# A change to a kernel

A Trainium2 kernel in Tile for eight cores. Each change is traced through the code before it is run; then its result is given, and at the end why.

## The inputs

From the reference program:

~~~python
D_MODEL = 1024
BATCH = 1
SEQ = 512
DEPTH = 1
CTX_LEN = 256
GRID_W = 64
CHUNK = 64
EPS = 1e-6
RET_HEADS = 4
RET_DK = 256
RET_DV = 512
RET_QK = RET_HEADS * RET_DK
RET_V = RET_HEADS * RET_DV
ROPE_THETA = 10000.0
ROPE_FREQS = RET_DK // 4
SSD_INNER = 2 * D_MODEL
SSD_HEADDIM = 64
SSD_HEADS = SSD_INNER // SSD_HEADDIM
SSD_GROUPS = 8
SSD_HPG = SSD_HEADS // SSD_GROUPS
SSD_STATE = 128
SSD_BC = SSD_GROUPS * SSD_STATE
SSD_CONV_W = 5
SSD_CONV_DIM = SSD_INNER + 2 * SSD_BC
SSD_NORM_GROUP = SSD_INNER // SSD_GROUPS
N_BRANCH = 2
IN_SIZES = (RET_QK, RET_QK, RET_V, RET_V, SSD_INNER, SSD_CONV_DIM, 2 * SSD_HEADS, N_BRANCH * D_MODEL)
IN_OFFSETS = tuple(int(o) for o in np.cumsum(IN_SIZES)[:-1])
IN_DIM = int(sum(IN_SIZES))
kernel_name = 'hybrid_retention_ssd_dit_layer'
_first_inputs = setup_float32
~~~

The reference program's inputs, by name, type and shape, before any split over the cores:

~~~text
x: bfloat16 [1, 512, 1024]
c: bfloat16 [1, 1024]
ctx: bfloat16 [1, 256, 1024]
c_ctx: bfloat16 [1024]
w_mod: bfloat16 [1, 1024, 3072]
b_mod: bfloat16 [1, 3072]
norm_pre_w: bfloat16 [1, 1024]
norm_post_w: bfloat16 [1, 1024]
w_in: bfloat16 [1, 1024, 14400]
ret_decay: bfloat16 [1, 2, 4]
ret_gn_w: bfloat16 [1, 2048]
ssd_conv_w: bfloat16 [1, 5, 4096]
ssd_conv_b: bfloat16 [1, 4096]
ssd_dt_bias: bfloat16 [1, 2, 32]
ssd_a_log: bfloat16 [1, 2, 32]
ssd_D: bfloat16 [1, 32]
ssd_norm_w: bfloat16 [1, 2048]
w_ret_o: bfloat16 [1, 2048, 1024]
w_ssd_o: bfloat16 [1, 2048, 1024]
w_out: bfloat16 [1, 1024, 1024]
~~~

## The kernel

This version passes the check below.

~~~python
import numpy as np
import ml_dtypes
import concourse.bass as bass
import concourse.tile as tile
from concourse import mybir
from concourse.kernels.custom_comms.mesh import (
    tile_mesh_allgather_device,
    tile_mesh_alltoall_device,
)
A8 = ("core_a", "core_b", "hbm")
GROUPS = [list(range(8))]
BF = mybir.dt.bfloat16
F32 = mybir.dt.float32
AF = mybir.ActivationFunctionType
ALU = mybir.AluOpType
EPS = 1e-6
def input_shard_spec():
    return {
        "w_mod": (None, None, A8),
        "b_mod": (None, A8),
        "ret_decay": (None, None, ("core_a", "core_b")),
        "ret_gn_w": (None, A8),
        "ssd_dt_bias": (None, None, A8),
        "ssd_a_log": (None, None, A8),
        "ssd_D": (None, A8),
        "ssd_norm_w": (None, A8),
    }
def rope_tables():
    t = np.arange(512)
    inv = 10000.0 ** (-np.arange(64, dtype=np.float64) / 64)
    ang = np.concatenate(
        [np.outer(inv, t // 64), np.outer(inv, t % 64)], axis=0
    )
    return np.concatenate([np.cos(ang), np.sin(ang)], axis=1).astype(ml_dtypes.bfloat16)
def kernel(tc, ins, outs):
    nc = tc.nc
    V, S, G, T, SP = nc.vector, nc.scalar, nc.gpsimd, nc.tensor, nc.sync
    out = outs[0]
    rope_dram = nc.inline_tensor(rope_tables(), name="rope_table")
    pid = nc.partition_id()
    head = pid // 2
    with tc.sbuf_pool(name="sb", bufs=1) as sb, tc.psum_pool(
        name="ps", bufs=1
    ) as pp:
        def sbt(shape, dt, name, bufs=1, tag=None):
            return sb.tile(shape, dt, name=name, tag=tag or name, bufs=bufs)
        def pst(name, dt=F32, cols=512):
            return pp.tile([128, cols], dt, name=name, tag="pj", bufs=5)
        def psx(name, dt=F32, cols=512):
            return pp.tile([128, cols], dt, name=name, tag="px", bufs=3)
        loads = {}
        def gate(load, *after):
            for a in after:
                tc.add_manual_dep(load.ins, a.ins.name, mybir.DependencyInfo(mybir.DependencyClass.Sync, mybir.DependencyReason.DATA), reason="load order")
            return load
        E = mybir.EngineType
        order = tc.manual_schedule(engines={E.PE, E.Activation, E.DVE, E.SP})
        order.__enter__()
        rowsa = sbt([16, 128], BF, "rowsa")
        rowsb = sbt([11, 128], BF, "rowsb")
        rowsc = sbt([12, 128], BF, "rowsc")
        wmod = sbt([128, 8, 384], BF, "wmod", tag="w2")
        xl = sbt([128, 4, 1024], BF, "xl", tag="w0")
        xc = sbt([128, 2, 1024], BF, "xc", tag="zg")
        cwb = sbt([6, 4096], BF, "cwb", tag="w3")
        bcb = sbt([128, 22], BF, "bcb")
        wx = sbt([128, 8, 512], BF, "wx", tag="w1")
        wv = sbt([128, 8, 264], BF, "wv")
        wdt = sbt([128, 8, 64], BF, "wdt")
        xlv = ins["x"][0].rearrange("(a p) d -> p a d", p=128)
        xcv = ins["ctx"][0].rearrange("(a p) d -> p a d", p=128)
        win = ins["w_in"][0].rearrange("(k p) n -> p k n", p=128)
        SP.dma_start(out=rowsa[0:8, :], in_=ins["c"].rearrange("o (a p) -> (o a) p", p=128))
        S.dma_start(out=rowsa[8:16, :], in_=ins["c_ctx"].rearrange("(a p) -> a p", p=128))
        wm1 = SP.dma_start(out=wmod[:], in_=ins["w_mod"][0].rearrange("(k p) n -> p k n", p=128))
        S.dma_start(out=rowsb[0:3, :], in_=ins["b_mod"].rearrange("o (b p) -> (o b) p", p=128))
        SP.dma_start(out=xl[:, 0, :], in_=xlv[:, 0, :])
        S.dma_start(out=rowsb[3:11, :], in_=ins["norm_pre_w"].rearrange("o (a p) -> (o a) p", p=128))
        SP.dma_start(out=xl[:, 1, :], in_=xlv[:, 1, :])
        S.dma_start(out=xl[:, 2, :], in_=xlv[:, 2, :])
        SP.dma_start(out=xl[:, 3, :], in_=xlv[:, 3, :])
        onesf = sbt([128, 128], F32, "onesf")
        V.memset(onesf[:], 1.0)
        idf = sbt([128, 128], F32, "idf")
        warm = sbt([128, 1], F32, "warm")
        S.activation(warm[:], onesf[:, 0:1], AF.Tanh)
        def sel(o, op, sign):
            G.affine_select(out=o[:], in_=onesf[:], pattern=[[-sign, 128]], compare_op=op, fill=0.0, base=0, channel_multiplier=sign)
        sel(idf, ALU.is_equal, 1)
        onesb = sbt([128, 512], BF, "onesb", tag="qkraw0")
        V.memset(onesb[:], 1.0)
        ident = sbt([128, 128], BF, "ident")
        V.tensor_copy(ident[:], idf[:])
        negh = sbt([128, 8], F32, "negh")
        V.memset(negh[:], -0.5)
        epsc = sbt([128, 2], F32, "epsc")
        V.memset(epsc[:, 0:1], EPS)
        V.memset(epsc[:, 1:2], 4 * EPS)
        G.dma_start(out=cwb[0:5, :], in_=ins["ssd_conv_w"][0])
        G.dma_start(out=cwb[5:6, :], in_=ins["ssd_conv_b"][:, :])
        ssq = sbt([128, 2, 6], F32, "ssq")
        sqj = sbt([128, 512], BF, "sqj", tag="ssrc")
        sqj2 = sbt([128, 512], BF, "sqj2", tag="srcv")
        rst = sbt([128, 6], F32, "rst")
        diag = sbt([128, 6, 128], BF, "diag")
        hl = sbt([128, 8, 512], BF, "hl")
        hc = sbt([128, 8, 256], BF, "hc")
        scl = sbt([128, 8, 2], F32, "scl")
        def rows_sq(t):
            src = xl[:, t, :] if t < 4 else xc[:, t - 4, :]
            S.activation(sqj[:], src[:, 0:512], AF.Square, accum_out=ssq[:, 0, t : t + 1])
            V.scalar_tensor_tensor(sqj2[:], src[:, 512:1024], 1.0, src[:, 512:1024], ALU.mult, ALU.mult, accum_out=ssq[:, 1, t : t + 1])
        def rows_pow(a, n):
            V.tensor_tensor(ssq[:, 0, a : a + n], ssq[:, 0, a : a + n], ssq[:, 1, a : a + n], ALU.add)
            S.activation(rst[:, a : a + n], ssq[:, 0, a : a + n], AF.Sqrt, bias=epsc[:, 0:1], scale=1.0 / 1024)
            V.reciprocal(rst[:, a : a + n], rst[:, a : a + n])
        def rows_diag(a, n):
            for t in range(a, a + n):
                V.tensor_scalar(diag[:, t, :], ident[:], rst[:, t : t + 1], None, ALU.mult)
        def htr(d, src, n, o):
            p = psx("phl", F32, 128 * n)
            for t in range(n):
                T.matmul(p[:, 128 * t : 128 * t + 128], src[:, t, 128 * d : 128 * d + 128], diag[:, o + t, :], start=True, stop=True)
            return p
        def hev(d, p, dst, c):
            if d % 2 == 0:
                V.tensor_scalar(dst[:, d, :], p[:], scl[:, d, c : c + 1], modv[:, d, c : c + 1], ALU.mult, ALU.add)
            else:
                S.activation(dst[:, d, :], p[:], AF.Identity, bias=modv[:, d, c : c + 1], scale=scl[:, d, c : c + 1])
        pr1 = psx("pr1", BF, 64)
        T.transpose(pr1[:, 0:16], rowsa[:], ident[0:16, 0:16])
        scb = sbt([128, 2, 8], BF, "scb")
        th = sbt([128, 16], F32, "th")
        S.activation(th[:], pr1[:, 0:16], AF.Tanh, scale=0.5)
        S.activation(warm[:], epsc[:, 0:1], AF.Sqrt)
        V.scalar_tensor_tensor(scb[:].rearrange("p a b -> p (a b)"), th[:], 1.0, pr1[:, 0:16], ALU.add, ALU.mult)
        warmp = pst("warmp")
        def warm_pe(n):
            for i in range(n):
                T.matmul(warmp[:], onesb[:, 0:128], onesb[:], start=True, stop=True)
        warm_pe(5)
        pm = psx("pm", F32, 8)
        for b in range(3):
            for k in range(8):
                T.matmul(pm[:, 2 * b : 2 * b + 2], wmod[:, k, 128 * b : 128 * b + 128], scb[:, :, k], start=(k == 0), stop=(k == 7))
        pr1b = psx("pr1b", BF, 64)
        T.transpose(pr1b[:, 0:11], rowsb[:], ident[0:11, 0:11])
        v1b = sbt([128, 11], F32, "v1b")
        V.tensor_copy(v1b[:], pr1b[:, 0:11])
        mods = sbt([128, 3, 2], F32, "mods")
        warm_pe(11)
        modi = V.scalar_tensor_tensor(mods[:], pm[:, 0:6].rearrange("p (a b) -> p a b", b=2), 0.5, v1b[:, 0:3].unsqueeze(2).to_broadcast([128, 3, 2]), ALU.mult, ALU.add)
        moda = sbt([128, 8, 6], F32, "moda")
        tile_mesh_allgather_device(tc, moda[:], mods[:].rearrange("p a b -> p (a b)"), "R p f -> S p R f", replica_groups=GROUPS, stream="mod")
        modv = moda[:].rearrange("p r (b c) -> p (r b) c", c=2)
        lastsend = [modi]
        modtrig = tc.last_collective.last_trigger
        queue = []
        def load(o, i, depth=2):
            d = SP.dma_start(out=o, in_=i)
            if len(queue) < depth:
                gate(d, lastsend[0])
            else:
                gate(d, queue[-depth])
            queue.append(d)
        for t in range(2):
            gate(SP.dma_start(out=xc[:, t, :], in_=xcv[:, t, :]), wm1)
        load(wx[:, :, 0:256], win[:, :, bass.ds(pid * 256 + 8192, 256)], 4)
        load(wx[:, :, 256:384], win[:, :, bass.ds(pid * 128 + 10240, 128)], 4)
        load(wx[:, :, 384:512], win[:, :, bass.ds(pid * 128 + 11264, 128)], 4)
        SP.dma_start(out=bcb[:, 0:8], in_=ins["ssd_dt_bias"].rearrange("o a b -> (o a b)").partition_broadcast(128))
        SP.dma_start(out=bcb[:, 8:16], in_=ins["ssd_a_log"].rearrange("o a b -> (o a b)").partition_broadcast(128))
        load(wdt[:], win[:, :, 12288:12352], 4)
        load(wv[:, :, 0:256], win[:, :, bass.ds(pid * 256 + 2048, 256)], 4)
        SP.dma_start(out=bcb[:, 16:20], in_=ins["ssd_D"].rearrange("o a -> (o a)").partition_broadcast(128))
        SP.dma_start(out=bcb[:, 20:22], in_=ins["ret_decay"].rearrange("o a b -> (o a b)").partition_broadcast(128))
        wkq = sbt([128, 2, 8, 256], BF, "wkq", tag="w3")
        wk, wq = wkq[:, 0], wkq[:, 1]
        load(wk, win[:, :, bass.ds(head * 256 + 1024, 256)], 4)
        load(wq, win[:, :, bass.ds(head * 256, 256)], 4)
        rope = sbt([128, 1024], BF, "rope", tag="rsrc")
        load(rope[:], rope_dram[:, :], 4)
        wzg = sbt([128, 8, 512], BF, "wzg")
        load(wzg[:, :, 0:256], win[:, :, bass.ds(pid * 256 + 6144, 256)], 4)
        load(wzg[:, :, 256:512], win[:, :, bass.ds(pid * 256 + 4096, 256)], 4)
        SP.dma_start(out=rowsc[0:8, :], in_=ins["norm_post_w"].rearrange("o (a p) -> (o a) p", p=128))
        SP.dma_start(out=rowsc[8:10, :], in_=ins["ret_gn_w"].rearrange("o (a p) -> (o a) p", p=128))
        SP.dma_start(out=rowsc[10:12, :], in_=ins["ssd_norm_w"].rearrange("o (a p) -> (o a) p", p=128))
        wgt = sbt([128, 8, 256], BF, "wgt")
        load(wgt[:, :, 0:128], win[:, :, bass.ds(pid * 128 + 12352, 128)], 4)
        load(wgt[:, :, 128:256], win[:, :, bass.ds(pid * 128 + 13376, 128)], 4)
        wso = sbt([128, 16, 1024], BF, "wso")
        wsov = ins["w_ssd_o"][0].rearrange("(k p) n -> p k n", p=128)
        wrov = ins["w_ret_o"][0].rearrange("(k p) n -> p k n", p=128)
        wov = ins["w_out"][0].rearrange("(k p) n -> p k n", p=128)
        for i in range(8):
            load(wso[:, 2 * i : 2 * i + 2, :], wsov[:, 2 * i : 2 * i + 2, :])
        for t in range(4):
            rows_sq(t)
        rows_pow(0, 4)
        rows_diag(0, 4)
        V.scalar_tensor_tensor(scl[:], modv[:, 8:16, :], 1.0, v1b[:, 3:11].unsqueeze(2).to_broadcast([128, 8, 2]), ALU.add, ALU.mult)
        cwx = sbt([6, 512], BF, "cwx")
        V.tensor_copy(cwx[:, 0:256], cwb[:, bass.ds(pid * 256, 256)])
        V.tensor_copy(cwx[:, 256:384], cwb[:, bass.ds(pid * 128 + 2048, 128)])
        V.tensor_copy(cwx[:, 384:512], cwb[:, bass.ds(pid * 128 + 3072, 128)])
        pxl = [pst(f"pxl{ct}") for ct in range(2)]
        ph = {}
        for d in range(3):
            ph[d] = htr(d, xl, 4, 0)
        for d in range(8):
            hev(d, ph[d], hl, 0)
            for ct in range(2):
                T.matmul(pxl[ct][:], wx[:, d, 128 * ct : 128 * ct + 128], hl[:, d, :], start=(d == 0), stop=(d == 7))
            if d + 3 < 8:
                ph[d + 3] = htr(d + 3, xl, 4, 0)
        mgt = sbt([128, 128], F32, "mgt")
        mlt = sbt([128, 128], F32, "mlt")
        mle = sbt([128, 128], F32, "mle")
        mge = sbt([128, 128], F32, "mge")
        half = sbt([128, 128], F32, "half")
        ui = sbt([128, 896], F32, "ui")
        with tc.issue_after(modtrig.ins):
            sel(mgt, ALU.is_gt, 1)
            sel(mge, ALU.is_ge, 1)
            sel(mlt, ALU.is_gt, -1)
            sel(mle, ALU.is_ge, -1)
            G.memset(half[:], 0.0)
            for a in range(2):
                for b in range(2):
                    G.tensor_copy(half[64 * a : 64 * a + 64, 64 * b : 64 * b + 64], idf[64 * a : 64 * a + 64, 64 * a : 64 * a + 64])
            G.iota(ui[:], pattern=[[1, 896]], base=-384, channel_multiplier=-1, allow_small_or_imprecise_dtypes=True)
        pr2 = psx("pr2", BF, 64)
        for ct in range(4):
            T.transpose(pr2[:, 6 * ct : 6 * ct + 6], cwx[:, 128 * ct : 128 * ct + 128], ident[0:6, 0:6])
        v2 = sbt([128, 4, 6], F32, "v2")
        V.tensor_copy(v2[:].rearrange("p a b -> p (a b)"), pr2[:, 0:24])
        dgw = sbt([128, 20, 128], BF, "dgw", tag="xw")
        for ct in range(4):
            G.tensor_tensor(dgw[:, 5 * ct : 5 * ct + 5, :], ident[:].unsqueeze(1).to_broadcast([128, 5, 128]), v2[:, ct, 0:5].unsqueeze(2).to_broadcast([128, 5, 128]), ALU.mult)
        act = [sbt([128, 768 if ct < 3 else 512], BF, f"act{ct}") for ct in range(4)]
        raws, rawcs = {}, {}
        def xl_mm(ct):
            p = pst("pxl")
            for k in range(8):
                T.matmul(p[:], wx[:, k, 128 * ct : 128 * ct + 128], hl[:, k, :], start=(k == 0), stop=(k == 7))
            return p
        def xl_ev(ct, p):
            raw = sbt([128, 516], BF, f"raw{ct}", 4, tag="raw")
            G.memset(raw[:, 0:2], 0.0)
            G.memset(raw[:, 514:516], 0.0)
            (S.copy if ct % 2 else V.tensor_copy)(raw[:, 2:514], p[:])
            raws[ct] = raw
        def xc_mm(ct):
            p = pst("pxc", F32, 256)
            for k in range(8):
                T.matmul(p[:], wx[:, k, 128 * ct : 128 * ct + 128], hc[:, k, :], start=(k == 0), stop=(k == 7))
            rawc = sbt([128, 260], BF, f"rawc{ct}", 3, tag="rawc")
            G.memset(rawc[:, 0:2], 0.0)
            G.memset(rawc[:, 258:260], 0.0)
            V.tensor_copy(rawc[:, 2:258], p[:])
            rawcs[ct] = rawc
        def conv(ct):
            a, nt = act[ct], (768 if ct < 3 else 512)
            q = pst("pcv")
            for k in range(5):
                T.matmul(q[:], dgw[:, 5 * ct + k, :], raws[ct][:, k : k + 512], start=(k == 0), stop=(k == 4))
            S.activation(a[:, nt - 512 : nt], q[:], AF.Silu, bias=v2[:, ct, 5:6])
        def convc(ct):
            q = pst("pcvc", F32, 256)
            for k in range(5):
                T.matmul(q[:], dgw[:, 5 * ct + k, :], rawcs[ct][:, k : k + 256], start=(k == 0), stop=(k == 4))
            S.activation(act[ct][:, 0:256], q[:], AF.Silu, bias=v2[:, ct, 5:6])
        bcf = sbt([128, 22], F32, "bcf")
        vt = sbt([128, 6, 256], BF, "vt")
        dtr = sbt([128, 6, 8], F32, "dtr")
        def vproj(t):
            p = pst("pv", F32, 264)
            for k in range(8):
                lh = hc[:, k, 128 * t : 128 * t + 128] if t < 2 else hl[:, k, 128 * (t - 2) : 128 * (t - 2) + 128]
                T.matmul(p[:], lh, wv[:, k, :], start=(k == 0), stop=(k == 7))
            S.copy(vt[:, t, :], p[:, 0:256])
            V.tensor_tensor(dtr[:, t, :], p[:, 256:264], bcf[:, 0:8], ALU.add)
        perms = {}
        def perm(w, nm):
            res = []
            for b in range(2):
                o = sbt([128, 8, 128], BF, f"{nm}perm{b}", tag=f"{nm}perm{b}")
                V.tensor_copy(o[:].rearrange("p k (a f) -> p k a f", a=2), w.rearrange("p k (a b f) -> p k b a f", a=2, b=2)[:, :, b])
                res.append(o)
            perms[nm] = res
        rows_sq(4)
        rows_sq(5)
        rows_pow(4, 2)
        p2 = xl_mm(2)
        xl_ev(0, pxl[0])
        xl_ev(1, pxl[1])
        rows_diag(4, 2)
        xl_ev(2, p2)
        V.tensor_copy(bcf[:], bcb[:])
        ph = {}
        for d in range(3):
            ph[d] = htr(d, xc, 2, 4)
        p3 = pst("pxl")
        for d in range(8):
            hev(d, ph[d], hc, 1)
            T.matmul(p3[:], wx[:, d, 384:512], hl[:, d, :], start=(d == 0), stop=(d == 7))
            if d + 3 < 8:
                ph[d + 3] = htr(d + 3, xc, 2, 4)
        V.tensor_copy(wv[:, :, 256:260], wdt[:, :, bass.ds(pid * 4, 4)])
        V.tensor_copy(wv[:, :, 260:264], wdt[:, :, bass.ds(pid * 4 + 32, 4)])
        xl_ev(3, p3)
        vproj(2)
        vproj(3)
        vproj(4)
        vproj(5)
        vproj(0)
        vproj(1)
        perm(wk, "k")
        xc_mm(0)
        xc_mm(1)
        xc_mm(2)
        xs0, xs1, bT, cT = act
        mgtb = sbt([128, 128], BF, "mgtb")
        mltb = sbt([128, 128], BF, "mltb")
        mleb = sbt([128, 128], BF, "mleb")
        mgeb = sbt([128, 128], BF, "mgeb")
        for o, i in ((mgtb, mgt), (mltb, mlt), (mleb, mle), (mgeb, mge)):
            V.tensor_copy(o[:], i[:])
        dgD = sbt([128, 4, 128], BF, "dgD")
        for h in range(4):
            V.tensor_scalar(dgD[:, h, :], ident[:], bcf[:, 16 + h : 17 + h], None, ALU.mult)
        dtf = dtr[:].rearrange("p a b -> p (a b)")
        dt = sbt([128, 6, 8], F32, "dt")
        S.activation(dt[:].rearrange("p a b -> p (a b)"), dtf, AF.Softplus)
        lg = sbt([128, 2], F32, "lg")
        S.activation(lg[:], bcf[:, 20:22], AF.Softplus, scale=-1.0)
        negA = sbt([128, 8], F32, "negA")
        S.activation(negA[:], bcf[:, 8:16], AF.Exp)
        av = sbt([128, 6, 8], F32, "av")
        V.scalar_tensor_tensor(av[:], dt[:], -1.0, negA[:].unsqueeze(1).to_broadcast([128, 6, 8]), ALU.mult, ALU.mult)
        conv(0)
        conv(1)
        pcs = psx("pcs", F32, 144)
        T.matmul(pcs[:, 0:24], mgt[:], av[:, :, 0:4], start=True, stop=True)
        T.matmul(pcs[:, 24:48], mlt[:], av[:, :, 4:8], start=True, stop=True)
        T.matmul(pcs[:, 48:72], mle[:], av[:, :, 0:4], start=True, stop=True)
        T.matmul(pcs[:, 72:96], mge[:], av[:, :, 4:8], start=True, stop=True)
        T.matmul(pcs[:, 96:144], onesf[:], av[:].rearrange("p a b -> p (a b)"), start=True, stop=True)
        ee = sbt([128, 144], F32, "ee")
        S.activation(ee[:], pcs[:], AF.Exp)
        wfb = sbt([128, 6, 2, 4], F32, "wfb")
        eev = ee[:, 0:48].rearrange("p (d c h) -> p c d h", d=2, c=6)
        V.tensor_tensor(wfb[:], eev, dt[:].rearrange("p c (d h) -> p c d h", d=2), ALU.mult)
        eiv = ee[:, 48:96].rearrange("p (d c h) -> p c d h", d=2, c=6)
        etot = ee[:, 96:144].rearrange("p (c d h) -> p c d h", c=6, d=2)
        ddt = sbt([128, 6, 4], F32, "ddt")
        V.tensor_tensor(ddt[:], dt[:, :, 0:4], dt[:, :, 4:8], ALU.subtract)
        nlb = sbt([128, 1], F32, "nlb")
        V.tensor_copy(nlb[:], lg[:, 1:2])
        lnq = -float(np.log(16.0))
        bfc = sbt([128, 3], F32, "bfc")
        V.tensor_scalar(lg[:], lg[:], -1.0, None, ALU.mult)
        V.memset(bfc[:, 2:3], lnq)
        V.tensor_scalar(bfc[:, 0:1], lg[:, 0:1], 256.0, lnq, ALU.mult, ALU.add)
        V.tensor_scalar(bfc[:, 1:2], lg[:, 1:2], 512.0, lnq, ALU.mult, ALU.add)
        tu = sbt([128, 896], F32, "tu")
        tb = sbt([128, 896], F32, "tb")
        V.tensor_scalar(tu[:], ui[:], 0.0, lg[:, 0:1], ALU.max, ALU.mult)
        V.tensor_scalar(tb[:], ui[:], 0.0, nlb[:, 0:1], ALU.min, ALU.mult)
        V.tensor_tensor(tu[:], tu[:], tb[:], ALU.add)
        conv(2)
        conv(3)
        convc(0)
        convc(1)
        convc(2)
        perm(wq, "q")
        mms = {}
        def mmul(c):
            cc = c + 2
            mm = sbt([128, 4, 128], BF, "mm", 4, tag="raw")
            for h in range(4):
                V.tensor_scalar(mm[:, h, :], mleb[:], ddt[:, cc, h : h + 1], dt[:, cc, 4 + h : 5 + h], ALU.mult, ALU.add)
            mms[c] = mm
        for c in range(4):
            mmul(c)
        cos, sin = rope[:, 0:512], rope[:, 512:1024]
        qkraw = {}
        def qk_mm(nm, b):
            p = pst("pqk")
            for k in range(8):
                T.matmul(p[:], perms[nm][b][:, k, :], hl[:, k, :], start=(k == 0), stop=(k == 7))
            r = sbt([128, 512], BF, f"{nm}raw{b}", tag=f"qkraw{b}")
            S.copy(r[:], p[:])
            qkraw[nm, b] = r
        def qk_rope(nm):
            res = []
            for b in range(2):
                o = sbt([128, 512], BF, f"{nm}rot{b}")
                t1 = sbt([128, 512], BF, "ropet", 2)
                t2 = sbt([128, 512], BF, "ropet", 2)
                V.tensor_tensor(t1[:], qkraw[nm, b][:], cos, ALU.mult)
                V.tensor_tensor(t2[:], qkraw[nm, 1 - b][:], sin, ALU.mult)
                V.tensor_tensor(o[:], t1[:], t2[:], ALU.subtract if b == 0 else ALU.add)
                res.append(o)
            return res
        xst = sbt([128, 6, 256], BF, "xst")
        bt = sbt([128, 6, 128], BF, "bt")
        xw = sbt([128, 6, 2, 256], BF, "xw")
        def tok(c):
            p = psx("ptr", BF, 384)
            T.transpose(p[:, 0:128], xs0[:, 128 * c : 128 * c + 128], ident[:])
            T.transpose(p[:, 128:256], xs1[:, 128 * c : 128 * c + 128], ident[:])
            T.transpose(p[:, 256:384], bT[:, 128 * c : 128 * c + 128], ident[:])
            S.copy(xst[:, c, :], p[:, 0:256])
            V.tensor_copy(bt[:, c, :], p[:, 256:384])
        def weigh(c):
            V.tensor_tensor(
                xw[:, c].rearrange("p d (h e) -> p d h e", h=4),
                xst[:, c, :].rearrange("p (h e) -> p h e", h=4).unsqueeze(1).to_broadcast([128, 2, 4, 64]),
                wfb[:, c].unsqueeze(3).to_broadcast([128, 2, 4, 64]),
                ALU.mult,
            )
        qk_mm("k", 0)
        tok(2)
        tok(3)
        qk_mm("k", 1)
        tok(4)
        tok(5)
        weigh(2)
        weigh(3)
        kcx = []
        for b in range(2):
            p = pst("pkc", F32, 256)
            for k in range(8):
                T.matmul(p[:], perms["k"][b][:, k, :], hc[:, k, :], start=(k == 0), stop=(k == 7))
            r = sbt([128, 256], BF, f"kcx{b}")
            S.copy(r[:], p[:])
            kcx.append(r)
        tok(0)
        tok(1)
        weigh(0)
        weigh(1)
        kl = qk_rope("k")
        pS = psx("pS")
        for c in range(4):
            T.matmul(pS[:, 128 * c : 128 * c + 128], bT[:, 256 + 128 * c : 384 + 128 * c], cT[:, 128 * c : 128 * c + 128], start=True, stop=True)
        ssc = sbt([128, 4, 128], BF, "ssc")
        S.copy(ssc[:].rearrange("p c i -> p (c i)"), pS[:])
        pin = [sbt([128, 2, 4, 128], BF, f"pin{i}", tag=f"kperm{i}") for i in range(2)]
        les = {}
        def seg(c):
            cc = c + 2
            rf = sbt([128, 4, 128], BF, "rf", 2)
            rb = sbt([128, 4, 128], BF, "rb", 2)
            G.tensor_tensor(rf[:], mleb[:].unsqueeze(1).to_broadcast([128, 4, 128]), av[:, cc, 0:4].unsqueeze(2).to_broadcast([128, 4, 128]), ALU.mult)
            G.tensor_tensor(rb[:], mgeb[:].unsqueeze(1).to_broadcast([128, 4, 128]), av[:, cc, 4:8].unsqueeze(2).to_broadcast([128, 4, 128]), ALU.mult)
            p = psx("pseg")
            T.matmul(p[:], mgtb[:], rf[:].rearrange("p h i -> p (h i)"), start=True, stop=False)
            T.matmul(p[:], mltb[:], rb[:].rearrange("p h i -> p (h i)"), start=False, stop=True)
            le = sbt([128, 4, 128], BF, "le", 4)
            S.activation(le[:].rearrange("p h i -> p (h i)"), p[:], AF.Exp)
            les[c] = le
        def segmul(c):
            mm = mms[c]
            V.tensor_tensor(mm[:], mm[:], ssc[:, c, :].unsqueeze(1).to_broadcast([128, 4, 128]), ALU.mult)
            V.tensor_tensor(pin[c // 2][:, c % 2], mm[:], les[c][:], ALU.mult)
        st = sbt([128, 4, 2, 256], BF, "st")
        s0 = sbt([128, 2, 256], BF, "s0")
        def contr(c, d):
            p = psx("pct", F32, 256)
            T.matmul(p[:], bt[:, c, :], xw[:, c, d, :], start=True, stop=True)
            return p
        def bch(c, d):
            return etot[:, c, d].unsqueeze(2).to_broadcast([128, 4, 64])
        def hv(ap):
            return ap.rearrange("p (h e) -> p h e", h=4)
        def state0(d):
            p = contr((0, 1)[d], d)
            V.tensor_copy(s0[:, d, :], p[:])
        def step(i, d):
            tgts = [2, 3, 4, 5] if d == 0 else [5, 4, 3, 2]
            c = ([1 - d] + tgts[:3])[i]
            prev = s0[:, d, :] if i == 0 else st[:, tgts[i - 1] - 2, d, :]
            p = contr(c, d)
            tm = sbt([128, 256], BF, "stm", 4)
            V.tensor_tensor(hv(tm[:]), hv(prev), bch(c, d), ALU.mult)
            V.tensor_tensor(st[:, tgts[i] - 2, d, :], tm[:], p[:], ALU.add)
        qk_mm("q", 0)
        seg(0)
        seg(1)
        qk_mm("q", 1)
        seg(2)
        seg(3)
        state0(0)
        state0(1)
        weigh(4)
        weigh(5)
        step(0, 0)
        step(0, 1)
        dl = sbt([128, 896], BF, "dl")
        S.activation(dl[:], tu[:], AF.Exp, bias=bfc[:, 2:3])
        df = sbt([128, 640], F32, "df", tag="tu")
        db = sbt([128, 640], F32, "db", tag="tb")
        S.activation(df[:], ui[:, 256:896], AF.Exp, bias=bfc[:, 0:1], scale=lg[:, 0:1])
        S.activation(db[:], ui[:, 256:896], AF.Exp, bias=bfc[:, 1:2], scale=nlb[:, 0:1])
        dc = sbt([128, 640], BF, "dc")
        zg = sbt([128, 4, 512], BF, "zg")
        def zgproj(t):
            p = pst("pzg")
            for k in range(8):
                T.matmul(p[:], hl[:, k, 128 * t : 128 * t + 128], wzg[:, k, :], start=(k == 0), stop=(k == 7))
            S.activation(zg[:, t, :], p[:], AF.Silu)
        ql = qk_rope("q")
        zgproj(0)
        step(1, 0)
        step(1, 1)
        zgproj(1)
        pr = sbt([128, 6, 512], BF, "pr")
        def score(j):
            p = pst("psc")
            for b in range(2):
                lh = kcx[b][:, 128 * j : 128 * j + 128] if j < 2 else kl[b][:, 128 * (j - 2) : 128 * (j - 2) + 128]
                T.matmul(p[:], lh, ql[b][:], start=(b == 0), stop=(b == 1))
            if j < 2:
                o = 128 - 128 * j
                dec = dc[:, o : o + 512]
            else:
                o = 384 - 128 * (j - 2)
                dec = dl[:, o : o + 512]
            V.tensor_tensor(pr[:, j, :], p[:], dec, ALU.mult)
        for j in (2, 3):
            score(j)
        step(2, 0)
        step(2, 1)
        for j in (4, 5):
            score(j)
        V.tensor_tensor(dc[:], df[:], db[:], ALU.add)
        score(0)
        score(1)
        step(3, 0)
        step(3, 1)
        zgproj(2)
        for c in range(4):
            segmul(c)
        pr1c = psx("pr1c", BF, 64)
        T.transpose(pr1c[:, 0:12], rowsc[:], ident[0:12, 0:12])
        v1c = sbt([128, 12], F32, "v1c")
        V.tensor_copy(v1c[:], pr1c[:, 0:12])
        yr = sbt([128, 4, 256], BF, "yr", tag="tb")
        stt = sbt([128, 8], F32, "stt")
        sj = sbt([128, 256], BF, "sj", 2)
        def pv(i):
            p = psx("ppv", F32, 256)
            for j in range(6):
                T.matmul(p[:], pr[:, j, 128 * i : 128 * i + 128], vt[:, j, :], start=(j == 0), stop=(j == 5))
            S.activation(yr[:, i, :], p[:], AF.Identity, accum_out=stt[:, i : i + 1])
            S.activation(sj[:], p[:], AF.Square, accum_out=stt[:, 4 + i : 5 + i])
        for i in range(4):
            pv(i)
        sta = sbt([128, 8, 8], F32, "sta")
        tile_mesh_allgather_device(tc, sta[:], stt[:], "R p f -> S p R f", replica_groups=GROUPS, stream="stat")
        zgproj(3)
        wro = [sbt([128, 4, 1024], BF, f"wro{i}", tag=f"w{i}") for i in range(4)]
        wo = [sbt([128, 4, 1024], BF, f"wo{i}", tag=("wzg", "hl")[i]) for i in range(2)]
        for i in range(8):
            load(wro[i // 2][:, 2 * (i % 2) : 2 * (i % 2) + 2, :], wrov[:, 2 * i : 2 * i + 2, :])
        xres = sbt([128, 512], BF, "xres")
        for hf in range(2):
            load(xres[64 * hf : 64 * hf + 64, :], ins["x"][0][bass.ds(pid * 64, 64), 512 * hf : 512 * hf + 512])
        for i in range(4):
            load(wo[i // 2][:, 2 * (i % 2) : 2 * (i % 2) + 2, :], wov[:, 2 * i : 2 * i + 2, :])
        gw = sbt([128, 8], BF, "gw")
        V.tensor_tensor(gw[:], modv[:, 16:24, 0], v1c[:, 0:8], ALU.mult)
        pgw = psx("pgw")
        for b in range(8):
            hf = b // 4
            T.matmul(pgw[64 * hf : 64 * hf + 64, 128 * (b % 4) : 128 * (b % 4) + 128], gw[:, b : b + 1].to_broadcast([128, 64]), ident[:], start=True, stop=True)
        gwb = sbt([128, 512], F32, "gwb", tag="qperm0")
        S.copy(gwb[:], pgw[:])
        yz = sbt([128, 4, 256], BF, "yz", tag="tu")
        sq2 = sbt([128, 4], F32, "sq2")
        rs2 = sbt([128, 4], F32, "rs2")
        yis = {}
        def inter(c):
            p = psx("pin_")
            T.matmul(p[:], cT[:, 128 * c : 128 * c + 128], st[:, c].rearrange("p d f -> p (d f)"), start=True, stop=True)
            yi = sbt([128, 2, 256], BF, "yi", 2)
            V.tensor_tensor(
                yi[:].rearrange("p d (h e) -> p d h e", h=4),
                p[:].rearrange("p (d h e) -> p d h e", d=2, h=4),
                eiv[:, c + 2].unsqueeze(3).to_broadcast([128, 2, 4, 64]),
                ALU.mult,
            )
            yis[c] = yi
        def yout(c):
            py = psx("py", F32, 256)
            yi = yis[c]
            for h in range(4):
                hs = slice(64 * h, 64 * h + 64)
                T.matmul(py[:, hs], pin[c // 2][:, c % 2, h, :], xst[:, c + 2, hs], start=(h == 0), stop=False)
                T.matmul(py[:, hs], dgD[:, h, :], xst[:, c + 2, hs], start=False, stop=False)
            T.matmul(py[:], ident[:], yi[:, 0, :], start=False, stop=False)
            T.matmul(py[:], ident[:], yi[:, 1, :], start=False, stop=True)
            V.tensor_tensor(yz[:, c, :], py[:], zg[:, c, 0:256], ALU.mult)
            S.activation(sj[:], yz[:, c, :], AF.Square, accum_out=sq2[:, c : c + 1])
        inter(0)
        inter(1)
        for c in range(4):
            yout(c)
            if c + 2 < 4:
                inter(c + 2)
        V.tensor_scalar(sq2[:], sq2[:], 1.0 / 256, EPS, ALU.mult, ALU.add)
        G.tensor_tensor(rs2[:], sq2[:], negh[:, 0:4], ALU.pow)
        ssrc = sbt([128, 8, 2, 64], BF, "ssrc")
        srcv = sbt([128, 8, 128], BF, "srcv")
        rsrc = sbt([128, 8, 2, 64], BF, "rsrc")
        rrcv = sbt([128, 8, 128], BF, "rrcv", tag="qperm1")
        def transpose_out(y, dst, wcol):
            for kt in range(2):
                p = psx("pto", BF, 512)
                for c in range(4):
                    T.transpose(p[:, 128 * c : 128 * c + 128], y[:, c, 128 * kt : 128 * kt + 128], ident[:])
                pv_, w = p[:].rearrange("p (s t) -> p s t", t=64), v1c[:, 8 + wcol + kt : 9 + wcol + kt]
                if kt == 0:
                    V.tensor_scalar(dst[:, :, kt, :], pv_, w, None, ALU.mult)
                else:
                    S.activation(dst[:, :, kt, :], pv_, AF.Copy, scale=w)
        gsrc = sbt([128, 8, 2, 64], BF, "gsrc")
        grcv = sbt([128, 8, 128], BF, "grcv")
        def gateproj(b):
            p = pst("pgt")
            for k in range(8):
                T.matmul(p[:], wgt[:, k, 128 * b : 128 * b + 128], hl[:, k, :], start=(k == 0), stop=(k == 7))
            S.activation(gsrc[:, :, b, :], p[:].rearrange("p (s t) -> p s t", t=64), AF.Tanh, scale=0.5)
        pst2 = sbt([128, 2, 8], F32, "pst2")
        V.tensor_copy(pst2[:], sta[:, bass.ds(head * 2, 2), :])
        mom = sbt([128, 8], F32, "mom")
        V.tensor_tensor(mom[:], pst2[:, 0, :], pst2[:, 1, :], ALU.add)
        V.tensor_scalar(mom[:], mom[:], 1.0 / 512, None, ALU.mult)
        var = sbt([128, 4], F32, "var")
        V.tensor_tensor(var[:], mom[:, 0:4], mom[:, 0:4], ALU.mult)
        V.scalar_tensor_tensor(var[:], mom[:, 4:8], EPS, var[:], ALU.add, ALU.subtract)
        rs3 = sbt([128, 4], F32, "rs3")
        G.tensor_tensor(rs3[:], var[:], negh[:, 0:4], ALU.pow)
        for c in range(4):
            V.tensor_scalar(yz[:, c, :], yz[:, c, :], rs2[:, c : c + 1], None, ALU.mult)
        gateproj(0)
        transpose_out(yz, ssrc, 2)
        tile_mesh_alltoall_device(tc, srcv[:], ssrc[:].rearrange("p s b t -> p s (b t)"), replica_groups=GROUPS, stream="ssd")
        for i in range(4):
            V.tensor_scalar(yr[:, i, :], yr[:, i, :], mom[:, i : i + 1], rs3[:, i : i + 1], ALU.subtract, ALU.mult)
            V.tensor_tensor(yr[:, i, :], yr[:, i, :], zg[:, i, 256:512], ALU.mult)
        gateproj(1)
        tile_mesh_alltoall_device(tc, grcv[:], gsrc[:].rearrange("p s b t -> p s (b t)"), replica_groups=GROUPS, stream="gate")
        transpose_out(yr, rsrc, 0)
        tile_mesh_alltoall_device(tc, rrcv[:], rsrc[:].rearrange("p s b t -> p s (b t)"), replica_groups=GROUPS, stream="ret")
        gv = grcv[:].rearrange("p r (b t) -> p r b t", b=2)
        def oproj(w, rcv, b, nm, lo, hi, o, p):
            for ct in range(lo, hi):
                for k in range(16):
                    T.matmul(p[:, 64 * ct : 64 * ct + 64], w[k // 4][:, k % 4, 128 * ct : 128 * ct + 128], rcv[:, k // 2, 64 * (k % 2) : 64 * (k % 2) + 64], start=(k == 0), stop=(k == 15))
            V.scalar_tensor_tensor(o[:, lo:hi, :], gv[:, lo:hi, b, :], 1.0, p[:, 64 * lo : 64 * hi].rearrange("p (c t) -> p c t", t=64), ALU.add, ALU.mult)
        os_ = sbt([128, 8, 64], BF, "os_")
        or_ = sbt([128, 8, 64], BF, "or_")
        mg = sbt([128, 8, 64], BF, "mg")
        oproj([wso[:, 4 * i : 4 * i + 4, :] for i in range(4)], srcv, 1, "pos", 0, 8, os_, pst("pos"))
        S.activation(warm[:], epsc[:, 0:1], AF.Sqrt)
        por = [pst("por0"), pst("por1")]
        po = pst("po")
        def wout(lo, hi):
            V.tensor_tensor(mg[:, lo:hi, :], os_[:, lo:hi, :], or_[:, lo:hi, :], ALU.add)
            for ct in range(lo, hi):
                for hf in range(2):
                    T.matmul(po[64 * hf : 64 * hf + 64, :], mg[:, ct, :], wo[ct // 4][:, ct % 4, 512 * hf : 512 * hf + 512], start=(ct == 0), stop=(ct == 7))
        oproj(wro, rrcv, 0, "por", 0, 6, or_, por[0])
        oproj(wro, rrcv, 0, "por", 6, 8, or_, por[1])
        wout(0, 6)
        wout(6, 8)
        so = sbt([128, 1], F32, "so")
        oj = sbt([128, 512], BF, "oj", tag="qkraw0")
        S.activation(oj[:], po[:], AF.Square, accum_out=so[:])
        of = sbt([128, 512], F32, "of", tag="wgt")
        V.tensor_tensor(of[:], po[:], gwb[:], ALU.mult)
        pss = psx("pss", F32, 2)
        T.matmul(pss[:, 0:1], half[:], so[:], start=True, stop=True)
        rs4 = sbt([128, 1], F32, "rs4")
        S.activation(rs4[:], pss[:, 0:1], AF.Sqrt, bias=epsc[:, 1:2], scale=1.0 / 1024)
        V.reciprocal(rs4[:], rs4[:])
        ob = sbt([128, 512], BF, "ob")
        V.scalar_tensor_tensor(ob[:], of[:], rs4[:, 0:1], xres[:], ALU.mult, ALU.add)
        oa = sbt([128, 8, 512], BF, "oa", tag="wso")
        tile_mesh_allgather_device(tc, oa[:], ob[:], "R p f -> S p R f", replica_groups=GROUPS, stream="out")
        ov = out[0].rearrange("(r t) (h c) -> h t r c", t=64, h=2)
        SP.dma_start(out=ov[0], in_=oa[0:64])
        S.dma_start(out=ov[1], in_=oa[64:128])
        order.__exit__(None, None, None)
~~~

## The check

Each version is built for the chip and then run in the instruction-level simulator with its race detector on. The run must end, and the outputs must be finite and agree with the reference within bounds. A version can fail by a data race, a semaphore race, a deadlock, NaN or inf, wrong values, a read of memory that it has not written, or a refusal by the build. The simulator fills memory that was never written with NaN and refuses most reads of bytes that still belong to an earlier tile. Tile gives a tile its slot at its first write; tiles of one tag take their slots in the order in which the code first writes them, while other ready work may be reordered; a deadlock over slots is found when the kernel is built.

## Change 1, to the kernel above

~~~diff
--- before.py
+++ after.py
@@ -3,6 +3,11 @@
 import concourse.bass as bass
 import concourse.tile as tile
 from concourse import mybir
+from concourse.libnrt import (
+    PhysicalAddress,
+    get_dma_mask_from_physical,
+    logical_to_physical_core_id,
+)
 from concourse.kernels.custom_comms.mesh import (
     tile_mesh_allgather_device,
     tile_mesh_alltoall_device,
@@ -690,8 +695,18 @@
         ob = sbt([128, 512], BF, "ob")
         V.scalar_tensor_tensor(ob[:], of[:], rs4[:, 0:1], xres[:], ALU.mult, ALU.add)
         oa = sbt([128, 8, 512], BF, "oa", tag="wso")
-        tile_mesh_allgather_device(tc, oa[:], ob[:], "R p f -> S p R f", replica_groups=GROUPS, stream="out")
+        order.__exit__(None, None, None)
+        with tc.collective(replica_groups=GROUPS, shared_outs=[oa[:]], sems=1, stream="out") as cc:
+            (recv,) = cc.sems
+            for arm in tc.SwitchCoreId([E.Pool]):
+                rank = arm.logical % 8
+                first = logical_to_physical_core_id(arm.logical - rank, arm.node_id_4, trn_type="TRN2")
+                node = [logical_to_physical_core_id(arm.logical - rank + r, arm.node_id_4, trn_type="TRN2") for r in range(8)]
+                masks = [get_dma_mask_from_physical(p, first) for p in node]
+                to = PhysicalAddress.from_phys(first)
+                cc.remote_dma(oa[:, rank, :], ob[:], remote_sem=recv, pid=to.pnc, routing_id=to.rid, dma_engine_mask=masks[rank])
+                if rank == 0:
+                    cc.wait_inc(recv, sum(bin(m).count("1") for m in masks), acquire=[oa[:]])
         ov = out[0].rearrange("(r t) (h c) -> h t r c", t=64, h=2)
         SP.dma_start(out=ov[0], in_=oa[0:64])
         S.dma_start(out=ov[1], in_=oa[64:128])
-        order.__exit__(None, None, None)
~~~

### Trace

1. The diff, in its order.
   - The import hunk adds `PhysicalAddress`, `get_dma_mask_from_physical` and `logical_to_physical_core_id`. It touches no buffer.
   - `order.__exit__(None, None, None)` moves from the last line to just after `oa` is declared. The final exchange and the two output DMAs leave the manual schedule of PE, Activation, DVE and SP.
   - `tile_mesh_allgather_device(tc, oa[:], ob[:], ...)` gives way to an open `tc.collective` with one semaphore, a Pool switch over core ids, one `remote_dma` per arm and one `wait_inc` in the arm where `rank == 0`.
   - The reads of `oa[0:64]` and `oa[64:128]` stay as printed. Tag `wso`, `oa` of [128, 8, 512] bf16 and `ob` of [128, 512] bf16 keep their shapes.

2. Do the new names exist before use? `E = mybir.EngineType` is set near the top of `kernel`, so `E.Pool` resolves. `rank`, `first`, `node`, `masks` and `to` are Python values made within the arm. The definitions behind the three imports are not shown, and neither is `tc.collective`. Nothing printed contradicts the calls, and the matter stays open only that far.

3. Is the early exit from the manual schedule a hazard? What follows it is the Pool switch, one DMA on SP and one on Activation. Before it, `ob` is written by `V.scalar_tensor_tensor(ob[:], of[:], rs4[:, 0:1], xres[:], ...)`. The `remote_dma` reads `ob[:]`, and Tile tracks that read after write by tile, in or out of the manual order. The neighbours on SP are the queued weight loads, all issued before. The move closes without harm: the order needed is a data dependency, not program order.

4. Are the shapes and the space right? A source `ob[:]` is 128 partitions by 512 bf16, 1024 bytes per partition. The target `oa[:, rank, :]` is also 128 by 512. For rank 0 the target is bytes 0 to 1023 of each partition's row, for rank 3 bytes 3072 to 4095, for rank 7 bytes 7168 to 8191. The tile `oa` takes 8192 bytes in a slot sized by `wso`, 16 * 1024 * 2 = 32768 bytes. No sender overlaps another and nothing runs past the row. Space does not grow.

5. Where does each core send? Run the arms.
   - Logical 0: `rank` = 0, `first` is the physical id of logical 0, `to` is that core, and the target is its `oa[:, 0, :]`.
   - Logical 3: `rank` = 3, `arm.logical - rank` = 0, so `first` is the same physical core. The target is the `oa[:, 3, :]` of core 0.
   - Logical 7: `rank` = 7, `first` is again the core of logical 0, and the target is its `oa[:, 7, :]`.

   Every arm has one destination, core 0. The old call spread each `ob` to all eight, by its pattern "R p f -> S p R f". The new exchange is a gather to one core.

6. Does the semaphore count agree? In arm 0, `wait_inc(recv, sum(bin(m).count("1") for m in masks), acquire=[oa[:]])` waits for the number of set bits over eight masks. Sender r uses `dma_engine_mask=masks[rank]`, one of those eight masks, against the same `first`. If each engine in a mask posts one increment, the sum is exactly what eight senders deliver. The Trainium skill says that each participating engine's last descriptor is a strongly ordered +1, landing after that engine's data, and that only the full count means that all data landed. Whether `remote_dma` posts exactly one per masked engine is not printed. A sum of all senders' increments cannot be met early by one sender, so no partial wait is visible here.

7. Could a sender write core 0's `oa` while `wso` is still read there? The readers of `wso` on core 0 are the matmuls of `oproj([wso[:, 4 * i : 4 * i + 4, :] ...], srcv, 1, ...)`. A remote core may be ahead. The block names `shared_outs=[oa[:]]`, and a collective under Tile carries ready signals that its peers wait for. How those are placed here is not printed, so this is no finding.

8. Now the reads. On core 0, `SP.dma_start(out=ov[0], in_=oa[0:64])` follows the `acquire=[oa[:]]`, so all eight columns are present. Row r of the output comes from column r: r = 0 gives tokens 0 to 63, r = 3 gives 192 to 255, r = 7 gives 448 to 511. Core 0's output is complete.

9. What does core 3 read? The two output DMAs stand outside the switch, so every core issues them. On core 3, who writes `oa` first? Its own arm writes to core 0's `oa`, not to its own. No arm has `to` equal to core 3. There is no local copy of `ob` into `oa`, and no `wait_inc` runs there, since `if rank == 0:` is false. Yet `oa[0:64]` spans 64 partitions by 8192 bytes, all of it unwritten under the name `oa`.

10. What bytes lie there on core 3? The tag is `wso` with one buffer, and the eight loads `load(wso[:, 2 * i : 2 * i + 2, :], ...)` filled it. The first 8192 bytes of each partition are the rows k = 0 to 3 of `w_ssd_o`. These still belong to the earlier tile, as no write on that core gave them to `oa`. A read of them is refused by the simulator. Were it let through, the layer's output on cores 1 to 7 would be weight values, finite but wrong.

11. Could a declaration close this? `shared_outs=[oa[:]]` tells the builder that the collective produces `oa`, so the slot may be granted and the build may pass. It moves no byte on cores 1 to 7. The one escape is that only core 0's run of the output DMAs is checked, with the stale reads on the rest unexamined. No printed line limits the reads or the comparison to core 0.

12. Does the Activation read differ? `S.dma_start(out=ov[1], in_=oa[64:128])` is the same on the upper half. On cores 1 to 7 it reads stale `wso` bytes too.

13. Weighing: the semaphore sum, the indices and the source dependency hold on core 0. The fault certain on every schedule is that seven cores read an `oa` that nobody wrote there, in a slot holding `wso`. It should be met at the first output DMA on such a core, as a refused read. Wrong values come second, if the read were allowed. A pass remains possible if only the first core's output counts and its reads alone are guarded.

Verdict before the run: it reads memory that it has not written, or goes out of bounds (chance of passing: 27 in 100).

### Result

The version read memory that it had not written, or went out of bounds.

~~~text
concourse.bass_interp.WorkerFailure: Worker process crashed during simulation: 3 (exit code 1), 4 (exit code 1), 5 (exit code 1), 7 (exit code 1)
Worker 3 raised RuntimeError: Attempt to read data for sbuf tensor oa_1535 (id: 180) accessed memory that's potentially conflicting with
- wso_242 (line 51, id: 41)
(The other workers' errors are in this exception's `raised`, and on stderr.)
~~~

## Trying a fix

Steps 9 and 10 found this fault: worker 3 is core 2, whose output DMA reads `oa_1535` over the stale bytes of `wso_242`. Every core issues that read, so the repair sends each `ob` to all eight cores and announces each receiver's own count.

~~~diff
--- before.py
+++ after.py
@@ -701,11 +701,10 @@
             for arm in tc.SwitchCoreId([E.Pool]):
                 rank = arm.logical % 8
-                first = logical_to_physical_core_id(arm.logical - rank, arm.node_id_4, trn_type="TRN2")
                 node = [logical_to_physical_core_id(arm.logical - rank + r, arm.node_id_4, trn_type="TRN2") for r in range(8)]
-                masks = [get_dma_mask_from_physical(p, first) for p in node]
-                to = PhysicalAddress.from_phys(first)
-                cc.remote_dma(oa[:, rank, :], ob[:], remote_sem=recv, pid=to.pnc, routing_id=to.rid, dma_engine_mask=masks[rank])
-                if rank == 0:
-                    cc.wait_inc(recv, sum(bin(m).count("1") for m in masks), acquire=[oa[:]])
+                masks = [get_dma_mask_from_physical(p, node[rank]) for p in node]
+                for dest in node:
+                    to = PhysicalAddress.from_phys(dest)
+                    cc.remote_dma(oa[:, rank, :], ob[:], remote_sem=recv, pid=to.pnc, routing_id=to.rid, dma_engine_mask=get_dma_mask_from_physical(node[rank], dest))
+                cc.wait_inc(recv, sum(bin(m).count("1") for m in masks), acquire=[oa[:]])
         ov = out[0].rearrange("(r t) (h c) -> h t r c", t=64, h=2)
         SP.dma_start(out=ov[0], in_=oa[0:64])
~~~

Each core now receives eight disjoint columns, 8192 bytes per partition, and its output DMAs wait for them. Sender and receiver derive each mask from the same ordered pair, so the totals should agree if a send adds one per set bit. The risks are that count, never proved by the stopped run, and 64 sends sharing one collective where eight stood. No space is added. A pass is likelier than not. Chance of passing: 73 in 100.

The patched version passed the check.

The run confirms that with every receiver filled the refused read is gone and the announced counts can be met; it does not prove one increment per mask bit, and the patched version was not run on a chip. The patch cures the fault. It gives up the gather to one core: each core makes eight sends instead of one. The two output DMAs are another place to mend.

## Why change 1 failed

The deciding rule is the check's refusal of a read of bytes that still belong to an earlier tile. It applies on each core by itself: a write to core 0's `oa` gives no bytes to any other core's. Before the change, `tile_mesh_allgather_device(tc, oa[:], ob[:], "R p f -> S p R f", ...)` wrote `oa` on every core, which protected the two output DMAs.

On a chip cores 1 to 7 would send `w_ssd_o` values to their `out`. Whether that spoils a used result depends on which cores' `out` is used and on whether `out` is shared, neither of which is printed.

The trace in hindsight. Steps 9 and 10 decided it, by the right cause.

Step 6 is false where it says that the `wait_inc` in arm 0 "waits for the number of set bits": by default it only declares the count, and later accesses to `oa` wait for it.

Step 11's doubts are settled: `shared_outs` supplies no bytes, and the reads are guarded on cores other than core 0 too. The failing version was built, since its error came from the simulation. The message lists four of the seven cores that step 13 counts; it does not say how far the others ran.

Steps 2, 6 and 7 rested on unprinted definitions. The pass of the patched version shows that the imported names and the collective work as called there, with the masks and counts taken per receiver.

To carry over. When an exchange that filled a tile on every core is replaced by sends to fewer cores, check every later read of the destination tile on the cores that now receive nothing, above all where its tag reuses an earlier tile's slot.
